# A change to a kernel

A Trainium2 kernel in Tile. Each change is traced through the code before it is run; then its result is given, and at the end why.

## The inputs

From the reference program:

~~~python
D_MODEL = 1024
BATCH = 1
SEQ = 512
DEPTH = 2
DEC_BATCH = 8
DEC_SEQ = 8
PAST_LEN = 4096
PAGE_SIZE = 128
N_MIXERS = 2
N_A = (DEPTH + 1) // 2
N_B = DEPTH // 2
A_WIDTH = 2 * D_MODEL
A_CONV = 3
B_WIDTH = 2 * D_MODEL
B_CONV = 4
B_HEADS = 4
B_DK = B_WIDTH // B_HEADS
B_DV = B_WIDTH // B_HEADS
B_CHUNK = 64
RMS_EPS = 1e-6
LN_EPS = 1e-5
kernel_name = "hybrid_shortconv_mlstm_step"
_drawn_inputs = setup_inputs
def setup_inputs(seed: int = 0) -> dict:
    key = jax.random.key(seed)
    ks = jax.random.split(key, 24)
    f32 = jnp.float32
    def nrm(k, shape, scale):
        return jax.random.normal(k, shape, f32) * scale
    ig_bias = nrm(ks[19], (N_B, B_HEADS), 0.1)
    fg_bias = jnp.linspace(3.0, 6.0, B_HEADS, dtype=f32)[None, :] + nrm(ks[20], (N_B, B_HEADS), 0.01)
    return {
        'x_prompt': nrm(ks[0], (BATCH, SEQ, D_MODEL), 1.0),
        'x_sample': nrm(ks[1], (DEC_BATCH, DEC_SEQ, D_MODEL), 1.0),
        'state_conv_a': nrm(ks[2], (N_A, DEC_BATCH, A_CONV - 1, A_WIDTH), 1.0),
        'state_conv_b': nrm(ks[3], (N_B, DEC_BATCH, B_CONV - 1, B_WIDTH), 1.0),
        'state_C': nrm(ks[4], (N_B, DEC_BATCH, B_HEADS, B_DK, B_DV), B_DK ** -0.5),
        'state_n': nrm(ks[5], (N_B, DEC_BATCH, B_HEADS, B_DK), B_DK ** -0.5),
        'state_m': nrm(ks[6], (N_B, DEC_BATCH, B_HEADS), 1.0),
        'norm_w': 1.0 + nrm(ks[7], (DEPTH, D_MODEL), 0.02),
        'final_norm_w': 1.0 + nrm(ks[8], (D_MODEL,), 0.02),
        'a_w_in': nrm(ks[9], (N_A, D_MODEL, 4 * A_WIDTH), D_MODEL ** -0.5),
        'a_conv_w': nrm(ks[10], (N_A, A_CONV, A_WIDTH), A_CONV ** -0.5),
        'a_w_out': nrm(ks[11], (N_A, A_WIDTH, D_MODEL), A_WIDTH ** -0.5),
        'b_w_in': nrm(ks[12], (N_B, D_MODEL, 2 * B_WIDTH), D_MODEL ** -0.5),
        'b_conv_w': nrm(ks[13], (N_B, B_CONV, B_WIDTH), B_CONV ** -0.5),
        'b_conv_b': nrm(ks[14], (N_B, B_WIDTH), 0.02),
        'b_w_q': nrm(ks[15], (N_B, B_WIDTH, B_HEADS * B_DK), B_WIDTH ** -0.5),
        'b_w_k': nrm(ks[16], (N_B, B_WIDTH, B_HEADS * B_DK), B_WIDTH ** -0.5),
        'b_w_v': nrm(ks[17], (N_B, B_WIDTH, B_HEADS * B_DV), B_WIDTH ** -0.5),
        'b_w_if': nrm(ks[18], (N_B, 3 * B_WIDTH, 2 * B_HEADS), (3 * B_WIDTH) ** -0.5),
        'b_b_if': jnp.concatenate([ig_bias, fg_bias], axis=-1),
        'b_skip': 1.0 + nrm(ks[21], (N_B, B_WIDTH), 0.02),
        'b_onorm_w': 1.0 + nrm(ks[22], (N_B, B_WIDTH), 0.02),
        'b_w_out': nrm(ks[23], (N_B, B_WIDTH, D_MODEL), B_WIDTH ** -0.5),
    }
def setup_inputs(seed=0):
    import zlib
    import numpy as np
    out = dict(_drawn_inputs(seed))
    spreads = {}
    factors = {}
    for name, (base, spread) in spreads.items():
        noise = np.random.default_rng([zlib.crc32(name.encode()), seed]).standard_normal(out[name].shape)
        drawn = base * np.exp(spread * noise) if base else spread * noise
        out[name] = __import__('jax').numpy.asarray(drawn.astype(out[name].dtype))
    for name, factor in factors.items():
        out[name] = (out[name] * factor).astype(out[name].dtype)
    return out
~~~

## The kernel

This version passes the check below. Parts that the changes do not touch are left out, as marked.

~~~python
from collections import deque
from contextlib import ExitStack, nullcontext
import numpy as np
import concourse.bass as bass
from concourse import mybir
F32 = mybir.dt.float32
F32R = mybir.dt.float32r
BF16 = mybir.dt.bfloat16
AF = mybir.ActivationFunctionType
ALU = mybir.AluOpType
PSUM = bass.MemoryType.PSUM
DRAM = bass.MemoryType.DRAM
P = 128
D = 1024
W = 2048
KD = D // P
NW = W // P
NH = 4
NP = 512
NS = 64
NT = NP + NS
BIG = 2.0 ** 100
KSCALE = 512.0 ** -0.5
HALVES = ((0, 256, 256), (256, 576, 512))
COLS = {}
# ... lines 26 to 31 left out
NCOL = _n
CST = {}
# ... lines 34 to 38 left out
NCST = _n
N_SLOT = 70
HT = NT // 2
PACE = 6.9
NSQ = 4
# ... lines 44 to 46 left out
LAG = 6
AHEAD = 2
FH = 2
SECOND = tuple(range(2, 16))
FI = 1
EARLY = 6.9
NEARLY = 5
SLOTS = {}
WARM = 28
KEEP = 3
def trunk(tc, io):
    nc = tc.nc
    ctx = ExitStack()
    with ctx:
        act = ctx.enter_context(tc.tile_pool(name="act", bufs=N_SLOT))
        wpool = ctx.enter_context(tc.tile_pool(name="wpool", bufs=2))
        const = ctx.enter_context(tc.tile_pool(name="const", bufs=1))
        small = ctx.enter_context(tc.tile_pool(name="small", bufs=2))
        accs = [None, None]
        bank_tag = ["blk"]
        def accumulators(name, blocks=None):
            for i in (1,) if blocks is None else (1, 0):
                if accs[i] is not None:
                    accs[i][0].close()
                    accs[i] = None
            for i in (0, 1) if blocks else (1,):
                stack = ctx.enter_context(ExitStack())
                accs[i] = stack, stack.enter_context(tc.tile_pool(name=f"{name}{i}", bufs=4, space=PSUM))
        loads = {}
        def load_buffers(tag, name, bufs=None):
            for t in ("C", "raw") if tag == "raw" else ("C",):
                if t in loads:
                    loads.pop(t)[0].close()
            stack = ctx.enter_context(ExitStack())
            loads[tag] = stack, stack.enter_context(tc.tile_pool(name=name, bufs=1)), bufs
        def load_tile(name, tag):
            uid[0] += 1
            return loads[tag][1].tile([P, 2, 512], F32, name=f"{name}{uid[0]}", tag=tag, bufs=loads[tag][2])
        dram = ctx.enter_context(tc.tile_pool(name="dram", bufs=1, space=DRAM))
        uid = [0]
        layer0 = [False]
        def X(n=NT, name="x"):
            uid[0] += 1
            if layer0[0]:
                return loads["C"][1].tile([P, n], F32, name=f"{name}{uid[0]}", tag="X", bufs=7)
            if name == "pu":
                return T(n, name=name)
            return loads["C"][1].tile([P, n], F32, name=f"{name}{uid[0]}", tag=name, bufs=3 if name == "ws" else 1)
        def T(n=NT, dt=F32, name="t"):
            uid[0] += 1
            SLOTS[f"{name}{uid[0]}"] = n
            return act.tile([P, n], dt, name=f"{name}{uid[0]}", tag="T")
        def R(n=NT, name="r"):
            return T(n, F32R, name)
        def mm(name="mm"):
            uid[0] += 1
            return accs[1][1].tile([P, 1024], F32, name=f"{name}{uid[0]}", tag="mm", bufs=2)
        def block(name="blk"):
            uid[0] += 1
            return accs[0][1].tile([P, 512], F32, name=f"{name}{uid[0]}", tag="blk", bufs=4)[:, 0:HT]
        def bank(name="b"):
            uid[0] += 1
            return accs[bank_tag[0] == "b1"][1].tile([P, 512], F32, name=f"{name}{uid[0]}", tag=bank_tag[0], bufs=4)
        def S(shape, dt=F32, name="s", bufs=2):
            uid[0] += 1
            return small.tile(shape, dt, name=f"{name}{uid[0]}", tag=name, bufs=bufs)
        def flat(acc, n=NT):
            return acc[:, 256:256 + n]
# ... lines 115 to 118 left out
        cols = const.tile([P, NCOL], F32, name="cols")
        cst = const.tile([P, NCST], F32, name="cst")
        g16 = const.tile([16, 42], F32, name="g16")
        def col(name, i=0):
            return cols[:, COLS[name] + i:COLS[name] + i + 1]
        def c(name, a=0, b=None):
            o, n = CST[name]
            return cst[:, o + a:o + (n if b is None else b)]
        last_hi, last_act = [], [None]
        def split(src, scale=None, n=NT):
            hi, lo = R(n, "hi"), R(n, "lo")
            if scale is None:
                nc.scalar.copy(hi, src)
                nc.vector.tensor_tensor(lo, src, hi.bitcast(F32), ALU.subtract)
            else:
                last_hi[:] = [nc.scalar.activation(hi, src, AF.Copy, scale=scale).ins]
                nc.vector.scalar_tensor_tensor(lo, src, scale, hi.bitcast(F32), ALU.mult, ALU.subtract)
            return hi, lo
        latest = [None]
        def later_load(**kw):
            with tc.issue_after(latest[0]):
                load(**kw)
        work = deque()
        def run(n=1):
            for _ in range(min(n, len(work))):
                work.popleft()()
        slow = deque()
        def drip():
            if slow:
                slow.popleft()()
        stream = deque()
        clock = [0.0, None]
        def tick(us):
            if clock[1] is not None:
                clock[0] += us
                while stream and clock[0] >= clock[1]:
                    clock[0] -= clock[1]
                    stream.popleft()[1]()
                    if len(stream) == 32 - NEARLY:
                        clock[1] = PACE
        def weight_tile():
            return load_tile("wr", "raw").rearrange("p a (k x) -> p (a k) x", x=P)
        def split_weights(raw, i, keep=False):
            if keep:
                hi, lo = [R(512, n).rearrange("p (k x) -> p k x", x=P) for n in ("kh", "kl")]
            else:
                uid[0] += 1
                hi = wpool.tile([P, 4, P], F32R, name=f"wh{uid[0]}", tag="hi", bufs=4)
                lo = wpool.tile([P, 4, P], F32R, name=f"wl{uid[0]}", tag="lo", bufs=4)
            last_act[0] = nc.scalar.copy(hi, raw[:, 4 * i:4 * i + 4, :]).ins
            nc.vector.tensor_tensor(lo, raw[:, 4 * i:4 * i + 4, :], hi.bitcast(F32), ALU.subtract)
            return hi, lo
        def raw_weights(chunk):
            raw = weight_tile()
            latest[0] = load(out=raw, in_=io["wts"][chunk]).ins
            return raw
        def weights(chunk, keep=False, raw=None):
            if raw is None:
                raw = raw_weights(chunk)
            return [split_weights(raw, i, keep) for i in range(2)]
        def step(acc, w, xs, k, first, last, parts=HALVES):
            hi, lo = w[k // 4]
            xh, xl = xs[k]
            for p, (a, x) in enumerate(((hi, xh), (hi, xl), (lo, xh))):
                for i, j, o in parts:
                    nc.tensor.matmul(acc[:, o:o + j - i], a[:, k % 4, :], x[:, i:j], start=(first and k == 0 and p == 0),
                                     stop=(last and k == 7 and p == 2))
        def products(acc, w, xs, first, last, pops=(), parts=HALVES, hook=None):
            fence = nullcontext
            for k in range(8):
                if hook and hook[0] == k:
                    ins = hook[1]()
                    fence = lambda: tc.issue_after(ins)
                with fence():
                    step(acc, w, xs, k, first, last, parts)
                if k in pops:
                    run()
                tick(0.735 if len(parts) == 2 else 0.36)
        def gemm(chunk0, nchunk, xs, pops=()):
            acc = mm("acc")
            for c_ in range(nchunk):
                products(acc, weights(chunk0 + c_), xs[8 * c_:8 * c_ + 8], c_ == 0, c_ == nchunk - 1, pops)
            return acc
        def parts_of(src):
            uid[0] += 1
            n = src.shape[1]
            hi, lo = [wpool.tile([P, n, P], F32R, name=f"w{t[0]}{uid[0]}", tag=t if n == 4 else t[0] + "x",
                                 bufs=4 if n == 4 else 2) for t in ("hi", "lo")]
            last_act[0] = nc.scalar.copy(hi, src).ins
            nc.vector.tensor_tensor(lo, src, hi.bitcast(F32), ALU.subtract)
            return hi, lo
        def mixed(xa, xb):
            a, b = T(name="fa"), T(name="fb")
            nc.vector.tensor_tensor(a[:, 0:HT], xa[:, 0:HT], xa[:, HT:NT], ALU.subtract)
            nc.vector.tensor_tensor(a[:, HT:NT], xb[:, HT:NT], a[:, 0:HT], ALU.add)
            nc.vector.tensor_tensor(b[:, 0:HT], xa[:, HT:NT], xb[:, HT:NT], ALU.subtract)
            nc.vector.tensor_tensor(b[:, HT:NT], xb[:, 0:HT], a[:, HT:NT], ALU.subtract)
            return split(a), split(b)
        def blocks_of(a, b, b11, xb):
            (ah, al), (bh, bl), (xh, xl) = a, b, xb
            f, g = slice(0, HT), slice(HT, NT)
            return {"t1": (ah[:, f], al[:, f]), "t2": (ah[:, g], al[:, g]), "t3": (bh[:, f], bl[:, f]),
                    "t4": (bh[:, g], bl[:, g]), "b11": b11, "b21": (xh[:, f], xl[:, f]), "b22": (xh[:, g], xl[:, g])}
        def forms(xa, xb):
            a, b = mixed(xa, xb)
            o = R(name="hl")
            nc.scalar.copy(o[:, 0:HT], xa[:, 0:HT])
            nc.vector.tensor_tensor(o[:, HT:NT], xa[:, 0:HT], o[:, 0:HT].bitcast(F32), ALU.subtract)
            return blocks_of(a, b, (o[:, 0:HT], o[:, HT:NT]), split(xb))
        ahead_of = {}
        def block_sums(r1, r2, n):
            a11, a12, a21, a22 = [r[:, i:n:2, :] for r in (r1, r2) for i in range(2)]
            s1, s2 = ([X(512, name="ws").rearrange("p (k x) -> p k x", x=P) for _ in range(2)] if n == 8 else
                      X(512, name="ws").rearrange("p (s k x) -> s p k x", s=2, x=P))
            nc.vector.tensor_tensor(s1, a21, a22, ALU.add)
            nc.vector.tensor_tensor(s2, s1, a11, ALU.add)
            return a11, a12, a21, a22, s1, s2
# ... lines 236 to 255 left out
        def block_pair(c1, c2, fs, xs, out1, out2, add, mid=None, then=None, pops=0, groups=None,
# ... lines 257 to 265 left out
            def product(bank_, block_, form, start):
                ws = [parts_of(g[block_]) for g in groups]
                for n, (w, g) in enumerate(zip(ws, fs)):
                    for j, forms_ in enumerate(g):
                        hi, lo = forms_[form]
                        for i, (a, x) in enumerate(((w[0], hi), (w[0], lo), (w[1], hi))):
                            nc.tensor.matmul(bank_, a[:, j, :], x, start=(start and n + j + i == 0),
                                             stop=(n == len(groups) - 1 and j == len(g) - 1 and i == 2), skip_group_check=True)
            def add_up(out, block_):
                for g in groups:
                    tt(g[out], g[out], g[block_], ALU.add)
# ... lines 277 to 291 left out
            product(bx, a12, "b21", False)
            if not layer0[0]:
                add_up(a21, a11)
            run(pops)
            if pops:
                drip()
            product(by, a21, "t3", False)
            if xs is None or add:
                nc.scalar.copy(p, by)
            else:
# ... lines 302 to 306 left out
            run(pops)
            mid = list(mid or ())
            for go in mid[0:2]:
                go()
# ... lines 311 to 343 left out
        def mark(w, x):
            for b in [block("mark") for _ in range(4)]:
                nc.tensor.matmul(b, w, x, start=True, stop=True)
        def plain(ba, bb, chunk, xs, start, w=()):
            w = w or weights(chunk)
            n = 4 * len(w)
            for k in range(n):
                (hi, lo), (xh, xl) = w[k // 4], xs[k]
                for i, (a, x) in enumerate(((hi, xh), (hi, xl), (lo, xh))):
                    for b, t in ((ba, 0), (bb, HT)):
                        nc.tensor.matmul(b, a[:, k % 4, :], x[:, t:t + HT], start=bool(start) and k == 0 and i == 0,
# ... lines 355 to 359 left out
        def gemm_pair(c1, c2, fs, xs, out1, out2, mid=None, then=None, pops=0):
            if (c1, c2) not in ahead_of:
                block_weights(c1, c2)
            block_pair(c1, c2, fs, xs, out1, out2, False, mid, then, pops)
        def gemm_first(c1, c2, fs, xs, out1, out2, mid, then):
            mid = [go() for go in mid]
            for c_, o in ((c1, out1), (c2, out2)):
                ba, bb = block(), block()
                plain(ba, bb, c_ + 1, xs, True)
                nc.scalar.copy(o[:, 0:HT], ba)
                nc.scalar.copy(o[:, HT:NT], bb)
            work.extend([lambda: None, *mid])
            block_pair(c1, c2, fs[0:4], None, out1, out2, True, then=then, pops=1)
        def sumsq(ssq, x, first, eng=nc.vector):
            if first:
                nc.scalar.activation(ssq, x, AF.Square)
            else:
                q = T(name="sq")
                nc.scalar.activation(q, x, AF.Square)
                eng.tensor_tensor(ssq, ssq, q, ALU.add)
        last_diag, last_sum = [], []
        def rms_columns(ssq, b, fast=False):
            n = ssq[0].shape[1] // b
            sums = bank("sums")[0:b, 0:n]
            for j, t in enumerate(ssq):
                for i in range(n):
                    last_sum[:] = [nc.tensor.matmul(sums[:, i:i + 1], t[:, b * i:b * i + b], c("ones", 0, 1), start=(i + j == 0),
                                                    stop=(i == n - 1 and j == len(ssq) - 1), skip_group_check=True).ins]
            m = S([P, 4], name="ms")[0:b, 0:n]
            nc.vector.tensor_scalar(m, sums, 1.0 / D, 1e-6, ALU.mult, ALU.add)
            r = S([P, 4], name="rs")[0:b, 0:n]
            if fast:
                nc.scalar.activation(r, sums, AF.Abs_reciprocal_sqrt, bias=col("eps")[0:b, :], scale=1.0 / D)
                t = S([P, 4], name="ts")[0:b, 0:n]
                nc.vector.scalar_tensor_tensor(t, r, -0.5, m, ALU.mult, ALU.mult)
# ... lines 395 to 399 left out
        def rms_spread(r):
            b, n = r.shape
            diag = T(b * n, name="diag")[0:b, :].rearrange("p (i t) -> p i t", t=b)
            acc = bank("rms")[:, 0:b * n]
            for i in range(n):
                last_diag[:] = [nc.vector.tensor_scalar(diag[:, i, :], ident[0:b, 0:b], r[:, i:i + 1], None, ALU.mult).ins]
                last_sum[:] = [nc.tensor.matmul(acc[:, b * i:b * i + b], c("ones")[0:b, :], diag[:, i, :],
                                                start=True, stop=True).ins]
            return acc
        def conv_steps(cv, u, ext, taps):
            n = len(taps)
            h = n - 1
            cs = cv[:, NP:NT].rearrange("p (b t) -> p b t", t=8)
            def first():
                nc.scalar.activation(cv, u, AF.Copy, scale=taps[h])
                nc.vector.tensor_copy(ext[:, :, h:h + 8], u[:, NP:NT].rearrange("p (b t) -> p b t", t=8))
            def tap(s):
                nc.vector.scalar_tensor_tensor(cv[:, s:NP], u[:, 0:NP - s], taps[h - s], cv[:, s:NP],
                                               ALU.mult, ALU.add)
                nc.vector.scalar_tensor_tensor(cs, ext[:, :, h - s:h - s + 8], taps[h - s], cs, ALU.mult, ALU.add)
            return [first] + [lambda s=s: tap(s) for s in range(1, n)]
        def conv(*args):
            for go in conv_steps(*args):
                go()
        load(out=cols, in_=io["cols"])
        half_ = const.tile([P, 8], F32, name="half")
        nc.gpsimd.memset(half_, -0.5)
        warm = const.tile([P, 256], BF16, name="warm")
        nc.vector.memset(warm, 0.0)
        def warm_up(n):
            b = bank("warm")
            for _ in range(n):
                ins = nc.tensor.matmul(b[:, 0:256], warm[:, 0:128], warm, start=True, stop=True).ins
            return ins
        accumulators("acc0", True)
        load_buffers("raw", "raw0", 4)
# ... lines 436 to 441 left out
        for k in range(KD):
            x = T(name="x")
            latest[0] = load(out=x, in_=io["xT"][k]).ins
            xs.append(x)
            if k in (0, 3):
                for c_ in range(2):
                    i = 4 * (k // 3)
                    latest[0] = load(out=raw01[c_][:, i:i + 4, :], in_=io["wts"][c_][:, i:i + 4, :]).ins
        acc01 = [mm("acc") for _ in range(2)]
        for k in range(KD):
            h1.append(split(xs[k], col("norm0", k)))
            if k in (0, 3):
                with tc.issue_after(last_hi[0]):
                    for c_ in range(2):
                        w01[c_].append(split_weights(raw01[c_], k // 3, True))
# ... lines 457 to 466 left out
        def raw_product(acc, w=None):
            if w is not None:
                products(acc, w, h1, True, True)
            raws.append(T(name="raw"))
            return nc.scalar.copy(raws[-1], flat(acc)).ins
        fs = []
        def first_blocks(j):
            for x, i in ((xs[2 * j], 2 * j), (xs[2 * j + 1], 2 * j + 1)):
                nc.vector.tensor_scalar(x, x, col("norm0", i), None, ALU.mult)
            b11 = [x[:, 0:HT] for x in h1[2 * j]]
            fs.append(blocks_of(*mixed(xs[2 * j], xs[2 * j + 1]), b11, h1[2 * j + 1]))
        raw_product(acc01[0])
        with tc.issue_after(raw_product(acc01[1])):
            w3 = weights(3)
            for k in range(NSQ, KD):
# ... lines 482 to 492 left out
        cpa = const.tile([P, NW, 2], F32, name="cpa")
# ... lines 494 to 496 left out
        for f in range(NW):
# ... lines 498 to 502 left out
            def gated(u=u, c_=cx[0], x=cx[1]):
                nc.vector.tensor_tensor(c_, c_, rb2, ALU.mult)
                nc.vector.tensor_tensor(u, x, c_, ALU.mult)
            def saved(u=u, cv=cv, f=f):
                nc.gpsimd.tensor_copy(cpa[:, f, :], u[:, NP - 2:NP])
                nc.vector.tensor_tensor(cv, cv, rb, ALU.mult)
# ... lines 509 to 512 left out
            if second:
                block_weights(4 * f + 2, 4 * f + 3)
            zb = [raw_weights(4 * f + i) for i in (2, 3)] if f and not second else None
            if f + 1 < NW:
                cx = [T(name="cx") if f < 11 else X(name="cx") for _ in range(2)]
            if f == 0:
# ... lines 519 to 525 left out
                mark(h1[0][0][:, 0:P], h1[0][0][:, 0:HT])
            elif f + 1 < NW:
                block_pair(4 * f + 4, 4 * f + 5, fs, None, *cx, False, pops=1)
            run(len(work))
            if 0 < f < NW - 2:
                block_weights(4 * f + 8, 4 * f + 9)
            def product(i):
                if f == 0:
                    return raws[i]
                acc = mm("acc")
                products(acc, weights(4 * f + i, raw=zb[i - 2]), h1, True, True)
                return flat(acc)
# ... lines 538 to 554 left out
        x1s = dram.tile([KD, P, NT], F32, name="x1s")
# ... lines 556 to 565 left out
        cpb = const.tile([P, NW, 3], F32, name="cpb")
        xcs = dram.tile([NW, P, NT], F32, name="xcs")
# ... lines 568 to 578 left out
        for f in range(NW):
# ... lines 580 to 595 left out
            if f >= 8:
                xm.append(split(u))
            elif f % 2:
                fm.append(forms(us[f - 1], u))
            cv = []
            def begin(f=f, u=u, ext_f=ext_f, cv=cv):
                cv.append(T(name="xc"))
                cv.extend(conv_steps(cv[0], u, ext_f, [col(f"cb{j}", f) for j in range(4)]))
                cv[1]()
            def end(f=f, u=u, ext=ext, cv=cv):
                nc.gpsimd.tensor_copy(cpb[:, f, :], u[:, NP - 3:NP])
                nc.scalar.activation(cv[0], cv[0], AF.Silu, bias=col("cbias", f))
                store_act(out=xcs[f], in_=cv[0])
                if f % 4 == 3:
                    store(out=io["exb_out"][f // 4], in_=ext)
                if f == NW - 1:
                    store(out=io["cpb_out"], in_=cpb)
# ... lines 613 to 619 left out
        def gates(group, tiles):
            w = S([P, P], name="wif")
            later_load(out=w, in_=io["wif"][group])
            for a, b, _ in HALVES:
                g = bank("g")
                for j in range(4):
                    nc.tensor.matmul(g[32 * j:32 * j + 32, 0:b - a], w[:, 32 * j:32 * j + 32], tiles[j][:, a:b],
                                     start=True, stop=True)
                if (a, group) == (0, 0) or (b, group) == (NT, 0):
                    nc.vector.tensor_copy(gacc[:, a:b], g[:, 0:b - a])
                else:
                    nc.vector.tensor_tensor(gacc[:, a:b], g[:, 0:b - a], gacc[:, a:b], ALU.add)
        def spread(t, dup, copy=nc.gpsimd.tensor_copy):
            for u in range(2):
                copy(
                    dup[:, 128 * u:128 * u + 128].rearrange("p (g s t) -> p g s t", g=4, s=4),
                    t[:, NP + 32 * u:NP + 32 * u + 32].rearrange("p (g t) -> p g t", t=8)
                    .unsqueeze(2).broadcast_to([P, 4, 4, 8]))
        def by_token(t, dup, scale, prompt, sample):
            pa, pb = bank("ta"), bank("tb")
            for it in range(4):
                nc.tensor.transpose(pa[:, 128 * it:128 * it + 128], t[:, 128 * it:128 * it + 128], ident)
            for u in range(2):
                nc.tensor.transpose(pb[:, 128 * u:128 * u + 128], dup[:, 128 * u:128 * u + 128], ident)
            ta, tb = T(512, name="ta"), T(256, name="tb")
            nc.scalar.activation(ta, pa, AF.Copy, scale=scale)
            nc.vector.tensor_scalar(tb, pb[:, 0:256], scale, None, ALU.mult)
            store_act(out=prompt, in_=ta.rearrange("p (i d) -> p i d", d=128))
            store(out=sample, in_=tb.rearrange("p (u d) -> p u d", d=128))
        vps = [dram.tile([P, 4, 512], F32, name=f"vps{h}") for h in range(NH)]
        kps = [dram.tile([4, P, 512], F32, name=f"kps{h}") for h in range(NH)]
        vss = [dram.tile([P, 2, 512], F32, name=f"vss{h}") for h in range(NH)]
        kss = [dram.tile([P, 2, 512], F32, name=f"kss{h}") for h in range(NH)]
# ... lines 653 to 656 left out
        def later_tile(f):
            x = T(name="x")
            later_load(out=x, in_=xcs[f])
            return x
        def mixed_load(j):
            xa, xb = later_tile(2 * j), later_tile(2 * j + 1)
            return lambda: fc.append(forms(xa, xb))
        def mixed_blocks(j):
            mixed_load(j)()
        def tokens(h, dt, v):
            dup = T(256, name="dup")
            spread(v, dup)
            s = slice(128 * dt, 128 * dt + 128)
            work.append(lambda: by_token(v, dup, 1.0, vps[h][:, :, s], vss[h][:, :, s]))
        for h in range(NH):
            vt = []
            for dt in (0, 2):
                f = 4 * h + dt
                pair = [T(name="v") for _ in range(2)]
                gemm_pair(96 + 2 * f, 98 + 2 * f, fm, xm, *pair, mid=[lambda j=j: mixed_blocks(j) for j in range(4)] if f == NW - 2 else None,
                          then=(100 + 2 * f, 102 + 2 * f) if f < NW - 2 else (176, 178))
                for i, v in enumerate(pair):
                    vt.append(v)
                    tokens(h, dt + i, v)
                if 4 <= f < 12:
                    work.extend(lambda f=8 + f - 4 + i: xc.append(split(later_tile(f))) for i in range(2))
            work.append(lambda h=h, vt=vt: gates(h, vt))
        assert not slow
        Sc, qcs = {}, {}
        FAR = (3, 0, 1)
        far = {h: [dram.tile([P, 512], F32, name=f"far{h}{i}") for i in range(3)] for h in FAR}
        nst = const.tile([P, NH, 2, 4, 4], F32, name="nst")
        def query_norm(st, dt, q):
            if dt == 0:
                st["qn"] = S([P, P], name="qn", bufs=3)
                nc.gpsimd.memset(st["qn"], 0.0)
            t = S([P, 64], name="qm")
            v = [a.rearrange("p (u g t) -> p u g t", u=2, t=8) for a in (q[:, NP:NT], t)]
            o = st["qn"].rearrange("p (g x) -> p g x", x=32)
            nc.gpsimd.tensor_tensor(v[1], v[0], nst[:, st["h"], :, dt, :].unsqueeze(3).broadcast_to([P, 2, 4, 8]), ALU.mult)
            for u in range(2):
                d = o[:, :, 8 * u:8 * u + 8]
                if dt:
                    nc.gpsimd.tensor_tensor(d, d, v[1][:, u], ALU.add)
                else:
                    nc.gpsimd.tensor_copy(d, v[1][:, u])
        later_load(out=nst.rearrange("p h u d g -> p (h u d g)"), in_=io["nst"])
        def unit(h, u, dt):
            uid[0] += 1
            halves = []
            for i in range(2):
                t = load_tile("c", "C")
                later_load(out=t, in_=io["cs"][(h * 2 + u) * 4 + dt][:, 2 * i:2 * i + 2])
                halves.append(t)
            return halves
        def query_state(st, ct, i):
            u, dt = divmod(i, 4)
            if i == 0:
                st["q"] = bank("qa")
            for g in (2, 3, 0, 1):
                nc.tensor.matmul(st["q"][32 * g:32 * g + 32, :],
                                 st["qp"][dt // 2][:, dt % 2, 128 * u + 32 * g:128 * u + 32 * g + 32],
                                 ct[g // 2][:, g % 2, :], start=(i == 0), stop=(i == 7))
            if i == 7:
                pn = bank("qn")
                nc.tensor.matmul(pn[:, 0:1], st["qn"], c("ones", 0, 1), start=True, stop=True)
                qc = T(513, name="qc")
                nc.scalar.copy(qc[:, 0:512], st["q"])
                nc.vector.tensor_copy(qc[:, 512:513], pn[:, 0:1])
                qcs[st["h"]] = qc
        def scores(st, dt):
            if dt == 0:
                st["s"] = [bank("s") for _ in range(3)]
            sb = st["s"]
            kh, kl = split(st["kt"][dt][:, 0:NP], n=NP)
            qh, ql = split(st["qt"][dt][:, 0:NP], n=NP)
            for p, (a, b) in enumerate(((kh, qh), (kh, ql), (kl, qh))):
                ends = dict(start=(dt == 0 and p == 0), stop=(dt == 3 and p == 2))
                nc.tensor.matmul(sb[0], a[:, 0:128], b[:, 0:512], **ends)
                nc.tensor.matmul(sb[1][:, 0:384], a[:, 128:256], b[:, 128:512], **ends)
                nc.tensor.matmul(sb[2][:, 0:256], a[:, 256:384], b[:, 256:512], **ends)
                nc.tensor.matmul(sb[1][:, 384:512], a[:, 384:512], b[:, 384:512], start=False, stop=ends["stop"],
                                 skip_group_check=True)
        def sample_scores(st, u):
            sb = st["s"]
            for dt in range(4):
                nc.tensor.matmul(sb[2][:, 256 + 128 * u:384 + 128 * u],
                                 st["kd"][dt // 2][:, 256 * (dt % 2) + 128 * u:256 * (dt % 2) + 128 * u + 128],
                                 st["qp"][dt // 2][:, dt % 2, 128 * u:128 * u + 128], start=(dt == 0), stop=(dt == 3))
            if u == 1:
                ss = [T(512, name="S") for _ in range(3)]
                nc.scalar.activation(ss[0], sb[0], AF.Copy, scale=KSCALE)
                nc.vector.tensor_scalar(ss[1], sb[1], KSCALE, None, ALU.mult)
                nc.scalar.activation(ss[2], sb[2], AF.Copy, scale=KSCALE)
                if st["h"] in far:
                    for t, d in zip(ss, far[st["h"]]):
                        store(out=d, in_=t)
                else:
                    Sc[st["h"]] = ss
        def second_norm(ms):
            for m in ms:
                nc.vector.scalar_tensor_tensor(xs[m], xs[m], col("norm1", m), rb, ALU.mult, ALU.mult)
                h2.append(split(xs[m]))
        h2 = []
        met = [(h, i) for h in FAR for i in range(8)]
        waiting = []
        def meet(h, i):
            query_state(heads[h], waiting.pop(), i)
            n = met.index((h, i)) + 1
            if n < len(met):
                waiting.append(unit(met[n][0], *divmod(met[n][1], 4)))
        heads = [dict(h=h, kt=[], qt=[], kd=[], qp=[]) for h in range(NH)]
        order = [4 * h + dt for h in (3, 0, 1, 2) for dt in range(4)]
        for h in (3, 0, 1, 2):
            st = heads[h]
            for dt in range(4):
                f = 4 * h + dt
                k, q = T(name="k"), T(name="q")
                def next_stage():
                    for m in range(KD):
                        x = T(name="x")
                        load(out=x, in_=x1s[m])
                        xs.append(x)
                    run(len(work))
                    second_norm(range(KD))
                if (h, dt) == (2, 3):
                    xs = []
                then = next(((128 + 4 * g, 130 + 4 * g, True) for i, g in enumerate(order) if i and order[i - 1] == f), None)
                if (h, dt) == (3, 0):
                    gemm_first(128 + 4 * f, 130 + 4 * f, fc, xc, k, q, [lambda j=j: mixed_load(j) for j in (4, 5)], then)
# ... lines 787 to 821 left out
        def z_tile(pops=()):
            f = sum(len(x) for x in zs.values())
            acc = gemm(192 + f, 1, h2, pops)
            z = T(name="z")
            if table:
                silu(z, flat(acc))
            else:
                nc.scalar.copy(z, flat(acc))
            zs[f // 4].append(z)
        table, last_silu, raw_z = [], [], []
        def silu(out, src):
            with tc.issue_after(table[0]):
                last_silu[:] = [nc.scalar.activation(out, src, AF.Silu).ins]
        def silu_table():
            with tc.issue_after(last_exp[0].ins):
                table.append(nc.scalar.preload_act_table_set("silu_and_others").ins)
            raw_z.extend(t for h in range(NH) for t in zs[h])
        keep = T(name="keep")
        load(out=keep[0:16, :], in_=io["keep"])
        G = {}
        def bt(ap):
            return ap.rearrange("p (b t) -> p b t", t=8)
        def gt(ap):
            return ap.rearrange("p (g t) -> p g t", t=8)
# ... lines 846 to 850 left out
        Rs, Rp, pick = R(name="Rs"), R(128, name="Rp"), const.tile([48, 16], F32R, name="pick")
# ... lines 852 to 855 left out
        def gate_rows():
# ... lines 857 to 873 left out
            for b in range(8):
                s = slice(NP + 8 * b, NP + 8 * b + 8)
                nc.vector.tensor_tensor_scan(M[:, s], lf[:, s], ig[:, s], g16[:, 2 + b:3 + b], ALU.add, ALU.max)
            store(out=io["m_out"], in_=M)
# ... lines 878 to 889 left out
            for u in range(2):
                tok = slice(32 * u, 32 * u + 32)
                def perm(row):
                    return bs[row:row + 16, 0:128].rearrange("p (g x) -> p g x", x=32)[:, :, 8 * u:8 * u + 8]
                def dupd(row):
                    return bs[row:row + 16, 128 + 128 * u:256 + 128 * u].rearrange("p (g s t) -> p g s t", g=4, s=4)
# ... lines 896 to 927 left out
        def decay_scores(h, t):
            eye = masks[:, 0:128]
            def onehot(r):
                return pick[:, r:r + 1].broadcast_to([48, P])
# ... lines 932 to 939 left out
            if t == 2:
                for u in range(2):
                    s = slice(256 + 128 * u, 384 + 128 * u)
                    nc.tensor.matmul(d[:, s], eye, masks[:, s], start=True, stop=False)
                    nc.tensor.matmul(d[:, s], onehot(4 * h), Rp[0:48, :], start=False, stop=True)
                    last_exp[:] = [nc.scalar.activation(e[:, s], d[:, s], AF.Exp, bias=G["s"][:, 1 + u, 4 * h:4 * h + 1])]
            if h not in Sc:
                Sc[h] = fetched.pop(("S", h))
            nc.vector.tensor_tensor(Sc[h][t], Sc[h][t], e, ALU.mult)
        seln = const.tile([P, 4], F32R, name="seln")
        with tc.issue_after(last_q):
            nc.scalar.copy(seln, c("seln"))
        def stack(src, scale, lows, out):
            hi = R(512, "sth")[:, 0:src.shape[1]]
            if scale is not None:
                nc.scalar.activation(src, src, AF.Copy, scale=scale)
            nc.scalar.copy(hi, src)
            nc.vector.scalar_tensor_tensor(out, hi.bitcast(F32), lows, src, ALU.mult, ALU.add)
        fetched = {}
        def fetch(name, *srcs, n=512):
            fetched[name] = []
            for src in srcs:
                t = T(n, name="ld")
                load(out=t, in_=src)
                fetched[name].append(t)
        def fetch_values(h):
            fetch(("v", h), *[vps[h][:, jt, :] for jt in range(4)])
        def fetch_stack(h):
            fetch(("vs", h), *[vss[h][:, u, :] for u in range(2)])
        def value_stack(h):
            st = heads[h]
            st["vst"] = []
            for raw in fetched.pop(("vs", h)):
                o = R(514, "vst")
                stack(raw, None, c("v_low"), o[:, 0:512])
                nc.scalar.copy(o[:, 512:514], c("v_one"))
                st["vst"].append(o)
        def key_stack(h, u):
            st = heads[h]
            raw, = fetched.pop(("ks", h, u))
            o = R(512, "kst")
            stack(raw, G["s"][:, 1 + u, 32 + 4 * h:33 + 4 * h], c("k_low"), o)
            pn = bank("pn")
            for dt in range(4):
                nc.tensor.matmul(pn[:, 4 * dt:4 * dt + 4], o[:, 128 * dt:128 * dt + 128], seln, start=True, stop=True)
            t = S([P, 4, 4], name="ns")
            nc.gpsimd.tensor_tensor(t, nst[:, h, u], G["dec"][:, 8 * h + 4 * u:8 * h + 4 * u + 4].unsqueeze(1)
                                    .broadcast_to([P, 4, 4]), ALU.mult)
            nc.vector.tensor_tensor(nst[:, h, u], pn[:, 0:16].rearrange("p (d g) -> p d g", g=4), t, ALU.add)
            st[u] = o
        ORDER = (2, 0, 1, 3)
        units = [(h, u, dt) for h in ORDER for u in range(2) for dt in range(4)]
        held = {}
        behind = []
        def load_unit(n):
            if n < len(units):
                h, u, dt = units[n]
                held[n] = []
                for i in range(2):
                    uid[0] += 1
                    t = load_tile("c", "C")
                    later_load(out=t, in_=io["cs"][(h * 2 + u) * 4 + dt][:, 2 * i:2 * i + 2])
                    held[n].append(t)
        def store_unit(after=None):
            while behind:
                n, cts = behind.pop(0)
                h, u, dt = units[n]
                for i, t in enumerate(cts):
                    ins = store(out=io["cs_out"][(h * 2 + u) * 4 + dt][:, 2 * i:2 * i + 2], in_=t).ins
                    if after is not None:
                        tc.add_manual_dep(ins, after.name, mybir.DependencyInfo(mybir.DependencyClass.NoSync,
                                                                                mybir.DependencyReason.DATA))
        def update(n):
            h, u, dt = units[n]
            st = heads[h]
            if "vst" not in st:
                value_stack(h)
            if u not in st:
                key_stack(h, u)
            m = n // 4 + 1
            j = (ORDER[m // 2], m % 2) if m < 8 else None
            if dt == 0 and j:
                fetch(("ks", *j), kss[j[0]][:, j[1], :])
                if j[1] == 0 and "vst" not in heads[j[0]] and ("vs", j[0]) not in fetched:
                    fetch_stack(j[0])
            if dt == 3 and j:
                key_stack(*j)
            cts = held.pop(n)
            if h == 2:
                query_state(st, cts, 4 * u + dt)
            load_unit(n + 1)
            kst, vst, dec = st[u], st["vst"][u], G["dec"]
            o = 8 * h + 4 * u
            rs = [bank("r") for _ in range(4)]
            for r in rs:
                nc.vector.memset(r[:, 0:1], 0.0)
            for g in (3, 2, 1, 0):
                s = slice(32 * g, 32 * g + 32)
                nc.tensor.matmul(rs[g], kst[s, 128 * dt:128 * dt + 128], vst[s, 0:512], start=True, stop=True)
            for g in (3, 2, 1, 0):
                ct = cts[g // 2][:, g % 2, :]
                ins = nc.vector.scalar_tensor_tensor(ct, ct, dec[:, o + g:o + g + 1], rs[g], ALU.mult, ALU.add).ins
                if g == 3:
                    store_unit(ins)
            behind.append((n, cts))
            if n == len(units) - 1:
                store_unit()
        stream.extend((units[n][0], lambda n=n: update(n)) for n in range(len(units)))
        def finish(h):
            while any(x[0] == h for x in stream):
                stream.popleft()[1]()
        def prep_values(h, jt):
            t = fetched[("v", h)][jt]
            a, b = R(514, "vh"), R(512, "vl")
            nc.scalar.copy(a[:, 0:512], t)
            nc.scalar.copy(a[:, 512:514], c("ones", 0, 2))
            nc.vector.tensor_tensor(b, t, a[:, 0:512].bitcast(F32), ALU.subtract)
            heads[h].setdefault("v", []).append((a, b))
        def prep_scores(h, t):
            st = heads[h]
            if t < 3:
                n = (512, 512, 256)[t]
                st.setdefault("p", []).append(split(Sc[h][t][:, 0:n], n=n))
            else:
                st["pst"] = R(256, "pst")
                stack(Sc[h][2][:, 256:512], None, c("k_low"), st["pst"])
        def preps(h):
            work.extend(lambda jt=jt: prep_values(h, jt) for jt in range(4))
            work.extend(lambda t=t: prep_scores(h, t) for t in range(4))
            work.append(lambda: "vst" in heads[h] or value_stack(h))
        def weighted_keys(h, dt):
            t, = fetched.pop(("k", h, dt))
            hi, lo = R(512, "hi"), R(512, "lo")
            for i in range(4):
                s, w = slice(128 * i, 128 * i + 128), G["cols"][:, 64 + 4 * h + 81 * i:65 + 4 * h + 81 * i]
                nc.scalar.activation(hi[:, s], t[:, s], AF.Copy, scale=w)
                nc.vector.scalar_tensor_tensor(lo[:, s], t[:, s], w, hi[:, s].bitcast(F32), ALU.mult, ALU.subtract)
            heads[h][("kw", dt)] = hi, lo
        def wide(acc, w3, vs, first, last):
            (wh, wl), (vh, vl) = w3, vs
            for p, (w, b) in enumerate(((wh, vh), (wl, vh), (wh, vl))):
                n = 258 if p < 2 else 256
                ends = dict(start=(first and p == 0), stop=(last and p == 2))
                nc.tensor.matmul(acc[:, 256:512], w, b[:, 0:256], **ends)
                nc.tensor.matmul(acc[:, 512:512 + n], w, b[:, 256:256 + n], skip_group_check=True, **ends)
        def numerators(h, it):
            st = heads[h]
            nums = st.setdefault("nums", [])
            acc = mm("num")
            for jt in range(it + 1):
                t, o = ((0, 0), (1, 0), (2, 0), (1, 384))[jt]
                o += 128 * (it - jt)
                wide(acc, [x[:, o:o + 128] for x in st["p"][t]], st["v"][jt], jt == 0, jt == it)
                tick(0.7)
            t = T(514, name="num")
            nc.scalar.copy(t, flat(acc, 514))
            nums.append(t)
        def sample_numerators(h):
            st = heads[h]
            qc = qcs[h]
            if "vst" not in st:
                value_stack(h)
            nc.vector.tensor_scalar(qc, qc, G["s"][:, 0, 64 + 4 * h:65 + 4 * h], None, ALU.mult)
            acc = mm("num")
            for u in range(2):
                w, v = st["pst"][:, 128 * u:128 * u + 128], st["vst"][u]
                nc.tensor.matmul(acc[:, 256:512], w, v[:, 0:256], start=(u == 0), stop=(u == 1))
                nc.tensor.matmul(acc[:, 512:770], w, v[:, 256:514], start=(u == 0), stop=(u == 1))
            nc.vector.tensor_tensor(qc, flat(acc, 513), qc, ALU.add)
            st["nums"].append(qc)
        def head_norm(h):
            nums = heads[h]["nums"]
# ... lines 1112 to 1162 left out
        def split_out(f):
            y2[f] = split(y2[f])
        def final_state(h, dt):
            st = heads[h]
            acc = mm("cp")
            for jt in range(4):
                wide(acc, [x[:, 128 * jt:128 * jt + 128] for x in st[("kw", dt)]], st["v"][jt], jt == 0, jt == 3)
                tick(0.7)
            t = T(514, name="cp")
            nc.scalar.copy(t, flat(acc, 514))
            store_act(out=io["cp_out"][4 * h + dt], in_=t)
        def fetch_keys(h, dt):
            fetch(("k", h, dt), kps[h][dt])
        x2 = []
        def fetch_x(m):
            fetch(("x1", m), x1s[m], n=NT)
        def first_half(m, pops=()):
            if m + 1 < KD:
                fetch_x(m + 1)
            x, = fetched.pop(("x1", m))
            acc = mm("acc")
            products(acc, weights(208 + 2 * m), y2[0:8], True, True, pops)
            nc.vector.tensor_tensor(x, flat(acc), x, ALU.add)
            x2.append(x)
        with tc.issue_after(last_q):
            nc.scalar.preload_act_table_set("natural_log_exp_and_others")
        run(len(work))
# ... lines 1190 to 1197 left out
        st = heads[2]
# ... lines 1199 to 1211 left out
        def decays(h):
            work.extend(lambda t=t: decay_scores(h, t) for t in range(3))
# ... lines 1214 to 1220 left out
        for h in range(NH):
# ... lines 1222 to 1232 left out
            if h in (0, 3):
                sample_numerators(h)
                head_norm(h)
            if h < 3 and "vst" not in heads[h + 1] and ("vs", h + 1) not in fetched:
                fetch_stack(h + 1)
            if h == 0:
# ... lines 1239 to 1274 left out
            if h == 2:
                work.append(lambda: "vst" in heads[3] or value_stack(3))
                work.extend(lambda f=f: split_out(f) for f in range(8, 12))
                fetch_x(0)
# ... lines 1279 to 1287 left out
        run(len(work))
        with tc.issue_after(last_silu[0]):
            nc.scalar.preload_act_table_set("abs_reciprocal_sqrt_and_small")
        cuts = [slice(0, 320), slice(320, NT)]
        ssq = T(name="ssq")
        sq = [None, None]
        def second_half(m, w, parts, hook=None):
            acc = mm("acc")
            products(acc, w, y2[8:16], True, True, parts=[(cuts[i].start, cuts[i].stop, 512 * i) for i in parts],
                     hook=hook)
            for i in parts:
                x = x2[m][:, cuts[i]]
                n = x.shape[1]
                nc.vector.tensor_tensor(x, acc[:, 512 * i:512 * i + n], x, ALU.add)
                sq[i] = ssq[:, cuts[i]] if m == 0 else T(n, name="sq")
                nc.scalar.activation(sq[i], x, AF.Square)
                if 0 < m < KD - 1:
                    nc.vector.tensor_tensor(ssq[:, cuts[i]], ssq[:, cuts[i]], sq[i], ALU.add)
        spread = [None, None]
        def columns(i):
            spread[i] = rms_columns([ssq[:, cuts[i]], sq[i]], (80, 128)[i], True)
            return last_sum[0]
        def row(i):
            spread[i] = rms_spread(spread[i])
            return last_sum[0]
# ... lines 1313 to 1326 left out
        def ahead(m):
            while len(wk) < min(m + AHEAD, KD):
                wk.append(weights(209 + 2 * len(wk), keep=len(wk) >= KD - KEEP))
            return wk[m]
# ... lines 1331 to 1335 left out
        for i in range(KEEP):
            with tc.issue_after(last_sum[0]) if i else nullcontext():
                second_half(KD - KEEP + i, wk[KD - KEEP + i], (1,), hook={0: (H0, lambda: columns(0)), 1: (H1, lambda: row(0))}.get(i))
            if i == 1:
                final(0)
        columns(1)
        with tc.issue_after(last_sum[0]):
            warm_up(WARM2)
        row(1)
# ... lines 1345 to 1348 left out
    def put(name, a):
        o, n = CST[name]
        cst[:, o:o + n] = a
# ... lines 1352 to 1377 left out
def _chunks(w):
    k, m = w.shape
    return w.reshape(k // D, KD, P, m // P, P).transpose(3, 0, 2, 1, 4)
def _arrays(a):
# ... lines 1382 to 1387 left out
    wts = np.concatenate([t.reshape(-1, P, KD, P) for t in (
        ain, _chunks(f["a_w_out"][0]), bin_[:NW], _chunks(f["b_w_v"][0]), kq, bin_[NW:], _chunks(f["b_w_out"][0]))], 0)
    blk = [c for c in range(8, 64) if c % 4 < 2 or c // 4 in SECOND]
    wts[blk] = wts[blk][:, :, [0, 2, 4, 6, 1, 3, 5, 7]]
    cols = np.zeros((P, NCOL), np.float32)
    def put(name, v):
        v = v.reshape(-1, P).T
        cols[:, COLS[name]:COLS[name] + v.shape[1]] = v
# ... lines 1396 to 1406 left out
    def ext(st):
        n = st.shape[1]
        e = np.zeros((4, P, 4, 8, 8 + n), np.float32)
        e[..., :n] = st.reshape(8, n, 4, 4, P).transpose(2, 4, 3, 0, 1)
        return e.reshape(4, P, -1)
# ... lines 1412 to 1422 left out
    ns = f["state_n"][0].reshape(2, 4, 4, 4, P).transpose(4, 2, 0, 3, 1)
# ... lines 1424 to 1428 left out
_OUTS = {
# ... lines 1430 to 1432 left out
def _results(r):
# ... lines 1434 to 1436 left out
    C = r["cs_out"].reshape(4, 2, 4, P, 4, 512).transpose(1, 4, 0, 2, 3, 5).reshape(8, NH, 512, 512)
# ... lines 1438 to 1448 left out
def kernel(**inputs):
# ... lines 1450 to 1455 left out
    for n, a in arrays.items():
        args[n] = nc.dram_tensor(n, a.shape, mybir.dt.from_np(a.dtype), kind="ExternalInput").ap()
    for n, s in _OUTS.items():
        args[n] = nc.dram_tensor(n, s, F32, kind="ExternalOutput").ap()
    with tile.TileContext(nc, schedule_with_timeline_sim=True) as tc:
        trunk(tc, args)
    r = run_bass_kernel_spmd(nc, [arrays], core_ids=[0])
    return _results(r.results[0])
~~~

## The check

Each version is built for the chip and then run in the instruction-level simulator with its race detector on. The run must end, and the outputs must be finite and agree with the reference within bounds. A version can fail by a data race, a semaphore race, a deadlock, NaN or inf, wrong values, a read of memory that it has not written, or a refusal by the build. The simulator fills memory that was never written with NaN and refuses most reads of bytes that still belong to an earlier tile. Tile gives a tile its slot at its first write; tiles of one tag take their slots in the order in which the code first writes them, while other ready work may be reordered; a deadlock over slots is found when the kernel is built.

## Change 1, to the kernel above

~~~diff
--- before.py
+++ after.py
@@ -711,19 +711,23 @@
             return halves
         def query_state(st, ct, i):
             u, dt = divmod(i, 4)
-            if i == 0:
+            one = st["h"] not in FAR
+            if i == 0 or one:
                 st["q"] = bank("qa")
             for g in (2, 3, 0, 1):
                 nc.tensor.matmul(st["q"][32 * g:32 * g + 32, :],
                                  st["qp"][dt // 2][:, dt % 2, 128 * u + 32 * g:128 * u + 32 * g + 32],
-                                 ct[g // 2][:, g % 2, :], start=(i == 0), stop=(i == 7))
+                                 ct[g // 2][:, g % 2, :], start=(one or i == 0), stop=(one or i == 7))
+            if i == (0 if one else 7):
+                qcs[st["h"]] = T(513, name="qc")
+                nc.scalar.copy(qcs[st["h"]][:, 0:512], st["q"])
+            elif one:
+                sums = qcs[st["h"]][:, 0:512]
+                nc.vector.tensor_tensor(sums, st["q"], sums, ALU.add)
             if i == 7:
                 pn = bank("qn")
                 nc.tensor.matmul(pn[:, 0:1], st["qn"], c("ones", 0, 1), start=True, stop=True)
-                qc = T(513, name="qc")
-                nc.scalar.copy(qc[:, 0:512], st["q"])
-                nc.vector.tensor_copy(qc[:, 512:513], pn[:, 0:1])
-                qcs[st["h"]] = qc
+                nc.vector.tensor_copy(qcs[st["h"]][:, 512:513], pn[:, 0:1])
         def scores(st, dt):
             if dt == 0:
                 st["s"] = [bank("s") for _ in range(3)]
@@ -1009,6 +1013,7 @@
                     if after is not None:
                         tc.add_manual_dep(ins, after.name, mybir.DependencyInfo(mybir.DependencyClass.NoSync,
                                                                                 mybir.DependencyReason.DATA))
+        last_bank = []
         def update(n):
             h, u, dt = units[n]
             st = heads[h]
@@ -1032,14 +1037,18 @@
             o = 8 * h + 4 * u
             rs = [bank("r") for _ in range(4)]
             for r in rs:
-                nc.vector.memset(r[:, 0:1], 0.0)
-            for g in (3, 2, 1, 0):
-                s = slice(32 * g, 32 * g + 32)
-                nc.tensor.matmul(rs[g], kst[s, 128 * dt:128 * dt + 128], vst[s, 0:512], start=True, stop=True)
-            for g in (3, 2, 1, 0):
+                with tc.issue_after(last_bank[0]) if last_bank else nullcontext():
+                    last_bank[:] = [nc.vector.memset(r[:, 0:1], 0.0).ins]
+            with tc.high_priority():
+                for g, r in enumerate(rs):
+                    s = slice(32 * g, 32 * g + 32)
+                    mul = nc.tensor.matmul(r, kst[s, 128 * dt:128 * dt + 128], vst[s, 0:512], start=True, stop=True).ins
+                    tc.add_manual_dep(mul, last_bank[0].name, mybir.DependencyInfo(mybir.DependencyClass.Sync,
+                                                                              mybir.DependencyReason.DATA))
+            for g in range(4):
                 ct = cts[g // 2][:, g % 2, :]
                 ins = nc.vector.scalar_tensor_tensor(ct, ct, dec[:, o + g:o + g + 1], rs[g], ALU.mult, ALU.add).ins
-                if g == 3:
+                if g == 0:
                     store_unit(ins)
             behind.append((n, cts))
             if n == len(units) - 1:
~~~

### Trace

1. Hunks in order.
   - `query_state`: a flag `one = st["h"] not in FAR`. With `FAR = (3, 0, 1)` it is true only for head 2. For head 2 there is a bank "qa" per call, `start` and `stop` true each time, a `T(513)` tile `qc` written at i = 0, and vector adds at i = 1..7. `qc` column 512 is written at i = 7.
   - New list `last_bank`.
   - `update`: the four memsets of `rs` are chained by `issue_after`. The four matmuls sit in `tc.high_priority()`, go in order 0..3, and each has a manual dependency on the last memset. The updates of `ct` go in order 0..3, and `store_unit(ins)` moves to g = 0.
   - Tags touched: the bank tag (4 slots), and "T" (70 slots).

2. `query_state` for heads 3, 0, 1. `one` is False. At i = 0 the bank is taken, `start=(i == 0)`, `stop=(i == 7)`. At i = 7 `i == (0 if one else 7)` is true, so `qcs[h]` is made and columns 0:512 are copied from the finished bank. `elif one` is skipped, then `pn` and column 512 follow. That is the old sequence with the copy placed before the `pn` matmul. Both columns are filled before `sample_numerators` reads 513 of them.

3. `query_state` for head 2 by hand.
   - i = 0: u = 0, dt = 0, bank A. Four matmuls write partitions 96.., 64.., 0.., 32.. respectively, as g = 2, 3, 0, 1 gives 64, 96, 0, 32; the list order is corrected here to 64, 96, 0, 32. Each has `start=True`.
   - Does one `start` clear another's result? The Trainium skill on PSUM gives the cleared region as bank × the 32-partition quadrants written. The four outputs are four quadrants, and nothing accumulates afterwards, so all 128 × 512 values stand. The copy reads exactly those.
   - i = 4: u = 1, dt = 0, new bank, `sums = sums + bank`.
   - i = 7: `i == 0` false, `elif one` true, add, then the `if i == 7` block. It is a separate `if`, so column 512 is written as well. Terms counted: 1 copy + 7 adds = 8, the same eight terms that one bank used to accumulate.

4. Operand legality of the add: `st["q"]` in PSUM and `sums` in SBUF, output in SBUF fp32. One PSUM tensor input is allowed for the vector engine. Both start at partition 0. Output and in1 are the same addresses elementwise in a two-source op, which has no two-port mode, so no split-half overlap arises.

5. Is `qcs[2]` ever read partly summed? Its readers are `sample_numerators(2)`, which in the old code would have raised KeyError before unit 7. As the earlier version built, unit 7 is traced before that read, and the access tracking then orders the adds before it.

6. Bank slots: question, can four banks be held at once? The new dependency makes every matmul wait for the fourth memset, so no `rs` bank can be given back before all four are held.
   - In the old form of head 2, `st["q"]` stayed open over units 0..7. With four slots the fourth `r` could then get its slot only after an earlier `rs` bank had been read. Joined to the new dependency this would have been a cycle.
   - Now trace unit n = 0: `key_stack` takes `pn`, read by the vector add into `nst`, closed. `query_state` takes "qa", read by the scalar copy, closed. Then r0..r3 take four slots as those release. The matmuls run, the four vector updates release them.
   - Unit 3: `key_stack(2, 1)` takes `pn` first, then "qa" read by the vector add, then four. Unit 7: "pn" for the next head, "qa", "qn", each with its last reader traced before the memsets. Unit 8, head 0: no query, four banks only. Unit 31: same, then the last `store_unit()`.
   - No tile with a later access is open in the printed code at the memsets. The FAR queries use `meet`, over 24 entries, in the query/key phase. The lines that finish it are left out, but they belong to the phase before `stream` is built.

7. Could an update be traced while another bank tile is open? `tick` is called from `products`, `numerators` and `final_state`; their accumulators are `mm`, another tag. `rms_columns` and `rms_spread` call no `tick`. `second_half` calls `products`, but its bank users run inside hooks and the stream is 32 units long, drained by `finish` before. `decay_scores` and `head_norm` are partly left out; in the shown parts no `tick` occurs between taking and reading a bank. This leaves a small unseen risk.

8. "T" slots: `qc` of head 2 now lives from unit 0 instead of unit 7, one more slot of 70 over seven units. Its first write waits only for releases of tiles traced earlier. The number live at that time cannot be totalled from the printed lines, because the main loop is partly left out. A full set of 70 there could be a deadlock at build. The remaining risk is noted.

9. The memset chain. First memset of unit 0: `last_bank` empty, `nullcontext`. Then r1 after r0, r2 after r1, r3 after r2; in unit 1, r0 after unit 0's r3. All on the vector engine and all backward edges in trace order, the same order in which the tag hands out slots. After the loop `last_bank[0]` is r3's memset, which is what the matmuls name.

10. Direction of `tc.add_manual_dep(mul, last_bank[0].name, ...)`. The existing call `add_manual_dep(ins, after.name, ...)` puts the store after `after`, traced earlier. So here `mul` depends on the memset, also traced earlier: no forward edge. Class Sync is right for vector to tensor engine. For g = 3 this edge coincides with the real write-after-write edge.

11. The four matmuls: `kst[s, ...]` and `vst[s, 0:512]` both at partitions 32g, K = 32, four row tiles. Different row tiles of one tiling mode must not write one bank × quadrant at a time; r0..r3 are simultaneously live tiles padded to a bank each, so four banks. `enumerate(rs)` pairs g with rs[g], and the update reads `rs[g]` with `dec[:, o + g]` and `cts[g // 2][:, g % 2, :]`. Pairing unchanged. `start=True` overwrites the memset column 0, whatever the bits are.

12. `high_priority` around matmuls: scheduling weight only, while the data edges from `key_stack`, `value_stack` and the memsets stay. Whether the name exists is not shown in the printed code; the use is an ordinary context manager, and nothing printed denies it.

13. `store_unit(ins)` at g = 0: g = 0 is now the first iteration, as g = 3 was. Unit n−1's stores are placed after unit n's first update; `behind` then gets n. Does the load of n+1, traced earlier, wait on a slot freed by store n−1, which waits for this update? The update needs banks, `kst`, `vst` and `cts` of n, none of them from load n+1. No cycle. At n = 31 `behind` holds (31, cts) and the final call stores it.

14. Weighing. Values match, no unordered access was found, and the riskiest change is the all-four-banks dependency. It closes on the per-call "qa" bank, released by `nc.vector.tensor_tensor(sums, st["q"], sums, ALU.add)`. What remains possible is a slot deadlock through unseen lines or the extra "T" tile. The forecast is a pass.

Verdict before the run: it passes the check (chance of passing: 83 in 100).

### Result

The version passed the check. It also gave the right result on a Trainium2 chip.

## Why change 1 passed

A near version deadlocked:

~~~text
DeadlockException: Deadlock detected!
Tile c2288_16136 (needed by I-16137, InstDMACopy from kernel.py::140) is waiting for a slot of tag 'C' of pool 'states2' (bufs=6); all of that tag's slots are held by c2164_15445, c2166_15447, c2240_15877, c2242_15879, c2266_16021, c2268_16023.
Tile r2246_15884 (needed by I-15888, InstMemset from kernel.py::1037) is waiting for a slot of tag 'b1' of pool 'acc21' (bufs=4); all of that tag's slots are held by qa2238_15872, r2243_15881, r2244_15882, r2245_15883.
[cut]
~~~

From that version to this one:

~~~diff
--- before.py
+++ after.py
@@ -712,17 +712,21 @@
         def query_state(st, ct, i):
             u, dt = divmod(i, 4)
-            if i == 0:
+            one = st["h"] not in FAR
+            if i == 0 or one:
                 st["q"] = bank("qa")
             for g in (2, 3, 0, 1):
                 nc.tensor.matmul(st["q"][32 * g:32 * g + 32, :],
                                  st["qp"][dt // 2][:, dt % 2, 128 * u + 32 * g:128 * u + 32 * g + 32],
-                                 ct[g // 2][:, g % 2, :], start=(i == 0), stop=(i == 7))
+                                 ct[g // 2][:, g % 2, :], start=(one or i == 0), stop=(one or i == 7))
+            if i == (0 if one else 7):
+                qcs[st["h"]] = T(513, name="qc")
+                nc.scalar.copy(qcs[st["h"]][:, 0:512], st["q"])
+            elif one:
+                sums = qcs[st["h"]][:, 0:512]
+                nc.vector.tensor_tensor(sums, st["q"], sums, ALU.add)
             if i == 7:
                 pn = bank("qn")
                 nc.tensor.matmul(pn[:, 0:1], st["qn"], c("ones", 0, 1), start=True, stop=True)
-                qc = T(513, name="qc")
-                nc.scalar.copy(qc[:, 0:512], st["q"])
-                nc.vector.tensor_copy(qc[:, 512:513], pn[:, 0:1])
-                qcs[st["h"]] = qc
+                nc.vector.tensor_copy(qcs[st["h"]][:, 512:513], pn[:, 0:1])
         def scores(st, dt):
             if dt == 0:
~~~

The riskiest place is the bank supply of `update`. `tc.add_manual_dep(mul, last_bank[0].name, ...)` makes all four products wait for the fourth memset, so no `r` bank can be released until all four are held. The tag has `bufs=4`, so at that moment no other bank may be waiting for a later unit.

Head 2 keeps this true because `if i == 0 or one:` takes a fresh "qa" bank per unit. That bank is drained in the same unit by `nc.scalar.copy(qcs[st["h"]][:, 0:512], st["q"])` or by `nc.vector.tensor_tensor(sums, st["q"], sums, ALU.add)`. The sum stays in SBUF as one copy plus seven adds.

The near version has the same four-bank wait but keeps one "qa" open from i = 0 to i = 7. Its message shows r2246 waiting while qa2238, r2243, r2244 and r2245 hold tag `b1`. The numbers place this in unit 0: qa2238, then the next unit's loads c2240 and c2242, then the four `r` tiles. The full tag `C` likely follows from the stopped updates.

In the kernel before the change, one "qa" also stayed open. There, a product had no edge to the last memset, so an `r` bank could be released before the fourth was taken. The four-slot rule comes from the code and the message.

The trace in hindsight. The forecast was right. Step 6 decided it: it counted four simultaneous `r` banks and saw that a "qa" open over units 0..7 would close a cycle, which is what the near version's message shows.

The pass settles the doubt of step 8 about the extra "T" tile, the doubt of step 12 about `high_priority`, and the doubt of step 7 about a bank held across an update. Steps 7 and 8 rested partly on left-out lines, and step 12 rested on a guess about the name. Step 6 also leaned on left-out lines for the end of the `meet` phase.

To carry over. When an added dependency makes a group of tiles all be held before any is released, count the tag's slots against the group plus every tile of that tag still open across it, such as an accumulator kept over several units.
